# A change to a kernel

A Trainium2 kernel in raw Bass. Each change is traced through the code before it is run; then its result is given, and at the end why.

## The inputs

From the reference program:

~~~python
D_MODEL = 1024
BATCH = 1
SEQ = 256
DEPTH = 1
MEM_TOKENS = 256
EPS = 1e-6
MLA_HEADS = 8
MLA_NOPE = 64
MLA_ROPE = 32
MLA_V = 64
MLA_Q_RANK = 256
MLA_KV_RANK = 128
ROPE_BASE = 10000.0
Q_BLOCK = 128
HY_WIDTH = D_MODEL - MLA_HEADS * MLA_V
HY_ORDER = 2
HY_DIRS = 2
HY_BANDS = 16
HY_EMB = 1 + 2 * HY_BANDS
HY_FFN = 64
HY_TARGET = 1e-2
HY_FAST_PCT = 0.3
HY_SLOW_PCT = 1.5
OFF_Q = 0
OFF_KV = OFF_Q + MLA_Q_RANK
OFF_KR = OFF_KV + MLA_KV_RANK
OFF_HY = OFF_KR + MLA_ROPE
IN_COLS = OFF_HY + 3 * HY_WIDTH
MEM_HEADS = 4
MEM_HEAD_DIM = D_MODEL // MEM_HEADS
N_GROUPS = 4
EXPERTS_PER_GROUP = 8
TOP_K_IN_GROUP = 2
D_EXPERT = 256
D_MIX = D_MODEL
D_LRU = D_MIX // 2
D_ATTN = D_MIX - D_LRU
N_LRU_BLOCKS = 8
LRU_BLOCK = D_LRU // N_LRU_BLOCKS
CONV_WIDTH = 4
LRU_C = 8.0
N_HEADS = 8
HEAD_DIM = D_ATTN // N_HEADS
MOBA_BLOCK = 256
MOBA_TOPK = 3
Q_CHUNK = 32
REL_BUCKETS = 32
REL_MAX_DIST = 128
N_EXPERTS = N_GROUPS * EXPERTS_PER_GROUP
EXPERT_TOPK = 2
MOE_ROWS = 128
N_MOD = 6
def setup_inputs(seed=0):
    out = dict(first_inputs(seed))
    for name, value in second_inputs(seed + 1).items():
        if name != "x":
            out[name + "_2"] = value
    return out
def setup_inputs(seed=0):
    import zlib
    import numpy as np
    out = dict(_drawn_inputs(seed))
    spreads = {}
    factors = {'q_norm_g': 2.975,
     'hy_freq': 5.737,
     'attn_out_g': 3.166,
     'hy_out_g': 2.954,
     'cross_norm_g': 8.0,
     'mem_norm_g': 5.685,
     'ffn_norm_g': 3.702,
     'b_route_group': 7.656,
     'b_route_expert': 4.25,
     'final_norm_g': 20.798,
     'b_ada_2': 3.617,
     'conv_b_2': 8.0,
     'w_gate_a_2': 3.259,
     'b_gate_a_2': 64.0,
     'b_gate_x_2': 23.312,
     'rel_bias_2': 2.814,
     'norm_lru_g_2': 94.589,
     'norm_attn_g_2': 79.118,
     'ln1_b_2': 2.69,
     'b_router_group_2': 38.42,
     'b_router_expert_2': 60.756,
     'ln2_b_2': 2.76}
    for name, (base, spread) in spreads.items():
        noise = np.random.default_rng([zlib.crc32(name.encode()), seed]).standard_normal(out[name].shape)
        drawn = base * np.exp(spread * noise) if base else spread * noise
        out[name] = __import__('jax').numpy.asarray(drawn.astype(out[name].dtype))
    for name, factor in factors.items():
        out[name] = (out[name] * factor).astype(out[name].dtype)
    return out
~~~

## The kernel

This version passes the check below. Parts that the changes do not touch are left out, as marked.

~~~python
import itertools
from contextlib import ExitStack
import concourse.bass as bass
import numpy as np
from concourse import mybir
F32 = mybir.dt.float32
F32R = mybir.dt.float32r
I32 = mybir.dt.int32
ALU = mybir.AluOpType
ACT = mybir.ActivationFunctionType
AXX = mybir.AxisListType.X
P = 128
S = 256
D = 1024
KD = D // P
# ... lines 16 to 24 left out
NE = G * EPG
FE = 256
NPAIR = 2 * S
WIN = {1: 32, 2: 64}
PAD = 64
SORTED = NPAIR + PAD
NX = {b: NPAIR // w for b, w in WIN.items()}
XSTART, XEXPERT, XCOUNT, XRANK = NE, NE + 16, NE + 32, NE + 40
RING = 4
# ... lines 34 to 73 left out
    put("iota", np.tile(np.arange(NPAIR), (P, 1)))
# ... lines 75 to 88 left out
    scale = (NOPE + ROPE) ** -0.5
# ... lines 90 to 201 left out
def two_blocks(nc, A, out):
    ctx = ExitStack()
    with ctx:
# ... lines 205 to 207 left out
        def sem(name):
            if name not in made:
                made[name] = ctx.enter_context(nc.semaphore(name))
            return made[name]
# ... lines 212 to 238 left out
        def T(name, rows=P):
            return tab[0:rows, TAB_AT[name]:TAB_AT[name] + dict(TABS)[name]]
        def C(name, k=0, w=1, rows=P):
            return col[0:rows, COL_AT[name] + k:COL_AT[name] + k + w]
        ident, ones, stack = T("ident"), T("ones"), T("stack")
# ... lines 244 to 285 left out
        gu_sb = area(at, 512)
# ... lines 287 to 296 left out
        y_high, y_low, y_gated = area(at + 1024, 512), area(at + 1536, 512), area(KD * SORTED + NPAIR, 512)
        onto = {1: three(area(at + 2560, 512), 2), 2: three(area(KD * SORTED, 512), 2)}
        listed, listed_x = [area(at + 3072 + 64 * q, 64).rearrange("p (e c) -> p e c", c=2) for q in range(2)]
        hb_x = {b: three(area(at + 3456, 2 * w), 2) for b, w in WIN.items()}
        y_last, y_last_low = area(at + 5632, 512), area(at + 6144, 512)
        turn_x, cur = area(at + 3200, 64), three(area(at + 3296, 4), 2)
# ... lines 303 to 334 left out
        def full(last, stage, j=0):
            last.then_inc(sem(f"bank_full{place(stage, j)[0]}"), 1)
# ... lines 337 to 340 left out
        def free(last, stage, j=0):
# ... lines 342 to 353 left out
        def vacated(sp, i):
# ... lines 355 to 357 left out
            for b, m in enumerate(MOE_AT):
                if m <= prev < m + RUNG[b]:
                    sp.wait_ge(sem(f"down_done{b + 1}"), prev - m + 1 + (RUNG[b] < NE and prev - m >= RING))
# ... lines 361 to 365 left out
        def R(ap):
            return bass.AP(rounded[ap.tensor.name], ap.offset, ap.ap)
# ... lines 368 to 374 left out
        def high(act, name, chunks):
            arrived(act, name)
            for c in chunks:
# ... lines 378 to 385 left out
                nc.scalar.activation(R(h), w, ACT.Copy).then_inc(sem("w_high"), 1)
        def low(dve, name, chunks):
            for c in chunks:
                dve.wait_ge(sem("w_high"), chunks_to(name, c))
                w, h = part_at(name, c)
                nc.vector.tensor_tensor(R(w), w, R(h), ALU.subtract).then_inc(sem("w_low"), 1)
# ... lines 392 to 437 left out
        def _(sp):
# ... lines 439 to 441 left out
            def experts(b):
# ... lines 443 to 448 left out
                first = RING
                if b == 0:
                    first = 3 * RING
# ... lines 452 to 459 left out
                    for e in range(RING + 1, first):
# ... lines 461 to 464 left out
                        sp.wait_ge(sem("down_done1"), last_user + 1)
                        sp.dma_start(ring[:, slot(base + q), GU:SLOT], w[e, :, GU:SLOT]).then_inc(sem(f"slot_down{q}"), 16)
                with sp.Fori(first, NE - RING + 1, RING) as e0:
                    for r in range(RING):
# ... lines 469 to 471 left out
                        sp.wait_ge(sem(f"gu_done{b + 1}"), e0 + (r - RING + 1))
                        sp.dma_start(ring[:, s, 0:GU], src[:, 0:GU]).then_inc(sem(f"slot_full{s}"), 16)
                        sp.wait_ge(sem(f"down_done{b + 1}"), e0 + (r - RING + 1))
# ... lines 475 to 477 left out
                if b == 1:
# ... lines 479 to 482 left out
                    sp.wait_ge(sem("down_done2"), NE - RING + 1)
                    sp.dma_start(ring[:, slot(base), GU:SLOT], src[:, GU:SLOT]).then_inc(sem("slot_down0"), 16)
                n = sp.value_load(tabi[0:1, XCOUNT:XCOUNT + 1], min_val=0, max_val=NX[b + 1] - 1)
                sp.wait_ge(sem(f"down_done{b + 1}"), NE - RING + 2)
# ... lines 487 to 522 left out
        def _(pe):
# ... lines 524 to 602 left out
            def hyena_tok(third):
                for j in range(2):
                    ready(pe, f"hy{third}", j)
                for t in range(TT):
                    ps = take(pe, f"hyT{third}", t)
                    for i in range(4):
                        last = tr(ps[:, i * P:(i + 1) * P], conv_t[:, i, t * P:(t + 1) * P], ident)
# ... lines 610 to 657 left out
            def ada_col(i):
# ... lines 659 to 662 left out
                for a, n in enumerate(parts):
# ... lines 664 to 666 left out
                    if a + 1 < len(parts):
                        mm(ps[:, 256:512], ident, T("iota")[:, 0:256], start=True, stop=True)
# ... lines 669 to 683 left out
            for j, srcs in ((0, (lat[:, :, 0:P], lat[:, :, P:QR])), (1, (lat[:, :, QR:QR + KVR], krb))):
                ps = take(pe, "latT", j)
                for a, src in enumerate(srcs):
                    for t in range(TT):
                        last = tr(ps[:, a * S + t * P:a * S + (t + 1) * P], src[:, t, :], ident)
# ... lines 689 to 725 left out
            def probs_T(stage, src):
                ps = take(pe, stage)
                for kt in range(TT):
                    for t in range(TT):
                        last = tr(ps[:, kt * S + t * P:kt * S + (t + 1) * P], src[:, t, kt * P:(kt + 1) * P], ident)
# ... lines 731 to 765 left out
            for j in range(4):
                ps = take(pe, "mixT", j)
                src, c = (AO, 2 * j) if j < 2 else (Z, 2 * j - 4)
                for a in range(2):
                    for t in range(TT):
                        pe.wait_ge(sem("normed"), upto(NORMS, "ao_n" if j < 2 else "z_n", t))
                        last = tr(ps[:, a * S + t * P:a * S + (t + 1) * P], src[:, t, (c + a) * P:(c + a + 1) * P], ident)
# ... lines 773 to 818 left out
            def moe(b):
# ... lines 820 to 841 left out
                acc = {}
                def start_sum(js):
                    for j in js:
                        acc[j] = take(pe, f"sct{b}", j)
                        mm(acc[j][:, :], ident if b == 1 else alpha, X[:, j // 2, (j % 2) * 512:(j % 2 + 1) * 512],
# ... lines 847 to 857 left out
                mm(ps[:, 0:NE], T("tri"), M12[:, 0, :], start=True, stop=True)
                mm(ps[:, NE:2 * NE], T("tri"), M12[:, 1, :], start=True, stop=False)
# ... lines 860 to 865 left out
                def gather(k, t):
                    for i, x in enumerate((xn_high, xn_low)):
                        last = mm(gx[k][:, :], R(x[:, t, k * P:(k + 1) * P]), R(sel[:, t, :]),
# ... lines 869 to 891 left out
                gu_bank, guT_bank, d_bank, list_bank = expert_banks(b)
                wide, gu_sum, sg, hb, xwin = expert_tiles(b)
# ... lines 894 to 896 left out
                def gate_up(xw, w):
                    if b == 2:
                        for k in range(KD):
                            for g in range(2):
                                o = k % 4 * 512 + g * 256
                                last = mm(gu_bank[g * wide:(g + 1) * wide, 0:256], xw[:, k, :], w[k // 4][:, o:o + 256],
                                          start=k == 0, stop=k == KD - 1)
                        return last
                    for k in range(KD):
                        g = wide * (k % sides)
                        last = mm(gu_bank[g:g + wide, :], xw[:, k, :], w[k // 4][:, k % 4 * 512:(k % 4 + 1) * 512],
                                  start=k < sides, stop=k >= KD - sides)
                    return last
                def gu_T():
                    for c in range(4 if b == 1 else 2):
                        last = tr(guT_bank[:, c * P:(c + 1) * P], gu_sb[:, c * P:(c + 1) * P], ident)
                    return last
                def down(w, hb=hb, d_bank=d_bank):
                    for f in range(2):
                        for half in range(2):
                            o = f * D + half * 512
                            g = 64 * half + 32 * f * (b == 1)
# ... lines 919 to 949 stand in the diff
                    return (r - 1) % RING if b == 1 and not (isinstance(e, int) and e < RING) else r
                def gate_arrived(e, r):
                    if b == 1 and isinstance(e, int) and e == RING:
                        pe.wait_ge(sem("fifth_gu"), 32)
                        return fifth_gu
                    q = rung(e, r)
                    i = base + r - (b == 1 and not (isinstance(e, int) and e < RING))
                    pe.wait_ge(sem(f"slot_full{slot(base + q)}"), (e - r) * (16 // RING) + 16 * (i // RING + 1))
                    return halves(ring[:, slot(base + q), :])
                def down_arrived(e, r):
                    if b == 1 and isinstance(e, int) and e == RING:
                        pe.wait_ge(sem("fifth_down"), 16)
                        return fifth_down
                    q = rung(e, r)
                    ahead = 16 * (NE // RING - (q == RING - 1)) if b == 2 else 0
                    more = 0 if b == 1 and r == 0 and not (isinstance(e, int) and e < RING) else 16
                    pe.wait_ge(sem(f"slot_down{q}"), (e - r) * (16 // RING) + more + ahead)
                    return ring[:, slot(base + q), GU:SLOT]
                def step(e, r, first=()):
                    if 1 not in first:
                        if isinstance(e, int) and e == 1:
                            ready(pe, f"slots{b}")
                        pe.wait_ge(sem(f"gu_sb{b}"), e)
                        gu_T().then_inc(sem(f"guT_done{b}"), 1)
                        if isinstance(e, int) and e == NE:
                            pe.wait_ge(sem("extra_x2"), 1)
                            slot_lists(b, list_bank).then_inc(sem("list2"), 1)
# ... lines 977 to 983 stand in the diff
                        pe.wait_ge(sem(f"xwin{b}"), e)
                    gate_up(xsT[:, :, 0:wide] if first_window else xwin[:, r % 2], gate_arrived(e, r)).then_inc(sem(f"gu_done{b}"), 1)
# ... lines 986 to 1017 stand in the diff
                    with pe.Fori(0, n) as j:
                        w = ring[:, slot(base + b - 1), :]
                        pe.wait_ge(sem(f"extra_x{b}"), j + b)
# ... lines 1021 to 1026 stand in the diff
                            slot_lists(b, gu_bank)
                        gu_T().then_inc(sem(f"extra_gT{b}"), 1)
                        pe.wait_ge(sem(f"extra_h{b}"), j + 1)
# ... lines 1030 to 1043 stand in the diff
            transposed("uT", XN, KD, "xn_u")
            ada(11)
            channel_out("xl", ["win0"], HT, low_x, banks_of("uT"))
            ada_col(10)
            ada_col(11)
# ... lines 1049 to 1133 left out
            for h in range(H1):
                pe.wait_ge(sem("a_norm"), TT * (h + 1))
                ps = take(pe, f"aT{h}")
                for c in range(3):
                    last = tr(ps[:, c * P:(c + 1) * P], prob2[:, h % 2, c * P:(c + 1) * P], ident)
# ... lines 1139 to 1163 left out
        def _(act):
# ... lines 1165 to 1180 left out
            def channel_evac(stage, dst, n, scale, bias=None, even=0):
                for j in range(even, n, 2):
                    ps = got(act, stage, j)
                    for a in range(2):
                        k = 2 * j + a
                        src = ps[:, a * S:(a + 1) * S]
                        if scale is None:
                            last = A_(dst[:, k, :], src, ACT.Copy)
                        elif bias is None:
                            last = A_(dst[:, k, :], src, ACT.Copy, scale=scale(k))
# ... lines 1191 to 1205 left out
            def decays(n, ts):
                for t in ts:
                    for d in range(2):
# ... lines 1209 to 1212 left out
                        A_(env[:, i % 2, :], dec[:, c:c + HW], ACT.Exp, scale=T("negt")[:, t:t + 1]
                           ).then_inc(sem("env"), 1)
            def high_evac(stage, dst, n, scale, bias=None):
                for j in (range(n) if isinstance(n, int) else n):
                    ps = got(act, stage, j)
                    for a in range(2):
                        k = 2 * j + a
                        src = ps[:, a * S:(a + 1) * S]
                        if scale is None:
                            last = A_(R(dst[:, k, :]), src, ACT.Copy)
                        elif bias is None:
                            last = A_(R(dst[:, k, :]), src, ACT.Copy, scale=scale(k))
                        else:
                            last = A_(R(dst[:, k, :]), src, ACT.Identity, scale=scale(k), bias=bias(k))
                    last.then_inc(sem("x_high"), 1)
            def copies(stage, dsts):
                for j, dst in enumerate(dsts):
                    ps = got(act, stage, j)
                    free(A_(dst, ps[:, :], ACT.Copy), stage, j)
            def spectra(n):
                copies(f"sp{n}", [k_c[n][:, 0, :], k_c[n][:, 1, :], k_s[n][:, 0, :], k_s[n][:, 1, :], k_c0[n]])
            def ada_evac(i):
                ps = got(act, f"ada{i}")
                free(A_(ada_sum(i), ps[:, :], ACT.Copy), f"ada{i}")
# ... lines 1237 to 1274 left out
            A_(latTb[:, 0, :], ps[:, 0:S], ACT.Copy, scale=C("q_norm_g", 0))
            free(A_(latTb[:, 1, :], ps[:, S:2 * S], ACT.Copy, scale=C("q_norm_g", 1)), "latT", 0)
            ps = got(act, "latT", 1)
            A_(latTb[:, 2, :], ps[:, 0:S], ACT.Copy, scale=C("kv_norm_g"))
            free(A_(latTb[:, 3, :], ps[:, S:2 * S], ACT.Copy), "latT", 1)
# ... lines 1280 to 1283 left out
            for j in range(4):
                ps = got(act, "uk", j)
                free(A_(KT[0:NOPE, 2 * j:2 * j + 2, :], three(ps[0:NOPE, :], 2), ACT.Copy), "uk", j)
# ... lines 1287 to 1297 left out
            for h in range(H1):
# ... lines 1299 to 1305 left out
                free(A_(probT[:, h % 2, :, :], three(ps[:, :], TT), ACT.Copy), f"pT{h}")
# ... lines 1307 to 1327 left out
            A_(KM[:, 4, :], ps[:, 0:S], ACT.Copy)
            free(A_(KM[:, 5, :], ps[:, S:2 * S], ACT.Copy), "mk", 2)
            for u in range(2):
# ... lines 1331 to 1333 left out
                free(A_(VM[:, 0, u * 512:(u + 1) * 512], ps[:, :], ACT.Copy), "mv", 2 * u)
# ... lines 1335 to 1362 left out
            A_(QX[:, 4, :], ps[:, 0:S], ACT.Copy)
            free(A_(QX[:, 5, :], ps[:, S:2 * S], ACT.Copy), "mq", 2)
            link(A_(idle, eps_2, ACT.Exp))
            def x_out(h):
                ps = got(act, f"xv{h}")
                A_(R(oT[:, 2 * h:2 * h + 2, :]), three(ps[:, :], 2), ACT.Copy).then_inc(sem("x_high"), 1)
            for h in range(XH):
# ... lines 1370 to 1379 left out
                if h >= 1:
# ... lines 1381 to 1383 left out
                    free(A_(probT[:, (h - 1) % 2, :, :], three(ps[:, :], TT), ACT.Copy), f"xT{h - 1}")
            ps = got(act, f"xT{XH - 1}")
            got(act, f"xv{XH - 3}")
            free(A_(probT[:, (XH - 1) % 2, :, :], three(ps[:, :], TT), ACT.Copy), f"xT{XH - 1}")
# ... lines 1388 to 1400 left out
            def moe(b):
# ... lines 1402 to 1405 left out
                if b == 2:
                    A_(alpha, ident, ACT.Copy, scale=ALPHA).then_inc(sem("diag2"), 1)
                channel_evac(f"rT{b}", HT, 4, gain, shift)
                A_(R(xn_high[:, 0, :]), XN[:, 0, :], ACT.Copy).then_inc(sem("xn_high"), 1)
                ps = got(act, f"rt{b}")
                free(A_(turned, ps[:, 0:S], ACT.Copy), f"rt{b}")
                A_(R(xn_high[:, 1, :]), XN[:, 1, :], ACT.Copy).then_inc(sem("xn_high"), 1)
                if b == 2:
                    for k in range(KD):
                        last = A_(diag2[:, k, :], ident, ACT.Copy, scale=mod[:, 40 + k:41 + k])
# ... lines 1416 to 1420 left out
                if b == 2:
                    for j in range(2):
                        ps = got(act, "g2r", j)
                        rows = slice(64 * j, 64 * j + 64)
                        free(A_(g2half[rows, :], ps[rows, :], ACT.Copy), "g2r", j)
                for k in range(0, KD, 2):
                    ps = got(act, f"gx{b}", k)
                    if shift is None:
                        last = A_(xsT[:, k, 0:NPAIR], ps[:, :], ACT.Copy, scale=gain(k))
# ... lines 1430 to 1432 left out
                if b == 1:
                    ps = got(act, "bias")
                    free(A_(brow[0:H1, :], ps[0:H1, :], ACT.Copy), "bias")
                    ready(act, "bias")
                    act.dma_start(bias_rows, brow[0:H1, :]).then_inc(sem("bias_out"), 16)
                gu_bank, guT_bank, d_bank, list_bank = expert_banks(b)
                wide, gu_sum, sg, hb, xwin = expert_tiles(b)
# ... lines 1440 to 1444 left out
                def silu(e):
                    act.wait_ge(sem("gsum1" if b == 1 else "guT_done2"), e + 1)
                    gate_silu().then_inc(sem(f"silu{b}"), 1)
                def evac_gu(e, first=False):
                    act.wait_ge(sem(f"gu_done{b}"), e + 1)
                    if not first:
                        act.wait_ge(sem(f"guT_done{b}"), e)
                    A_(gu_sb[:, 0:gu_cols], gu_bank[:, 0:gu_cols], ACT.Copy).then_inc(sem(f"gu_sb{b}"), 1)
                def weigh(e, i):
                    if b == 1:
                        act.wait_ge(sem("cur1"), e + 1)
                        act.wait_ge(sem("down_done1"), e + 1)
                    else:
                        act.wait_ge(sem("y_gated2"), e + 1)
                    high_part(i).then_inc(sem(f"y_high{b}"), 1)
                def high_part(i):
                    if b == 1:
                        return A_(R(y_high), d_bank[:, :], ACT.Copy, scale=cur[:, i, 1:2])
                    return A_(R(y_high), y_gated, ACT.Copy)
                for e in range(RING):
                    if e >= 1:
                        silu(e - 1)
# ... lines 1467 to 1480 stand in the diff
                    weigh(NE - 1, 1)
                    act.wait_ge(sem("y_gated2"), NE + 1)
                    A_(R(y_last), y_gated, ACT.Copy).then_inc(sem("y_high2"), 1)
                with act.If(n > 0):
                    with act.Fori(0, n) as j:
                        act.wait_ge(sem(f"extra_gu{b}"), j + 1)
                        A_(gu_sb[:, 0:gu_cols], gu_bank[:, 0:gu_cols], ACT.Copy).then_inc(sem(f"extra_gs{b}"), 1)
                        act.wait_ge(sem("extra_sum1" if b == 1 else "extra_gT2"), j + 1)
                        gate_silu().then_inc(sem(f"extra_s{b}"), 1)
                        if b == 1:
                            act.wait_ge(sem("extra_down1"), j + 2)
                        else:
# ... lines 1493 to 1501 stand in the diff
                if j % 2:
                    act.wait_ge(sem("f_gain"), j)
                square(HTf[:, 1536:2048], ps[:, :], ssq_f[:, j:j + 1])
            act.wait_ge(sem("mean"), MEANS.index((0, 0)) + 1)
            link(A_(HTf[:, 0:1024], X[:, 0, :], ACT.Square, bias=mean_z[0, 0], accum_out=ssq_z[0, 0]))
# ... lines 1507 to 1513 left out
            act.wait_ge(sem("bias_out"), 16)
# ... lines 1515 to 1556 left out
            A_(th[:, :, :], th[:, :, :], ACT.Sqrt).then_inc(sem("mult"), 1)
# ... lines 1558 to 1572 left out
            def attention_out(i):
# ... lines 1574 to 1577 left out
                A_(R(aoT[:, i, :]), ps[:, 0:S], ACT.Copy, scale=C("norm_attn_g_2", i)).then_inc(sem("x_high"), 1)
            act.wait_ge(sem("lru_out"), 1)
            for i in range(4):
                A_(R(loT[:, i, :]), hh[:, i, :], ACT.Copy, scale=C("norm_lru_g_2", i)).then_inc(sem("lo_g"), 1)
# ... lines 1582 to 1620 left out
            for u in range(2):
                ps = got(act, "sct2", 2 + u)
                A_(behind[:, u, 0:512], ps[:, :], ACT.Copy, accum_out=z[:, u:u + 1]).then_inc(sem("squares"), 1)
            deviation_of(3, 0)
            act.wait_ge(sem("squares"), squared[0] + 2)
            link(A_(z[:, 2:3], z[:, 0:1], ACT.Copy, scale=-1.0 / D))
            A_(mean_z[3, 1], z[:, 1:2], ACT.Identity, scale=-1.0 / D, bias=z[:, 2:3]).then_inc(sem("mean"), 1)
            act.wait_ge(sem("mean"), MEANS.index((3, 1)) + 1)
            for u in range(2):
                ps = got(act, "sct2", 2 + u)
# ... lines 1631 to 1636 left out
        def _(dve):
# ... lines 1638 to 1645 left out
            def norm_done(tag):
                order.append(tag)
                assert tuple(order) == tuple(n for n, _ in NORMS[:len(order)])
# ... lines 1649 to 1660 left out
            def channel_evac(stage, dst, n, scale, bias=None, even=1):
                for j in range(even, n, 2):
                    ps = got(dve, stage, j)
                    for a in range(2):
                        k = 2 * j + a
                        src = ps[:, a * S:(a + 1) * S]
                        if scale is None:
                            last = V.tensor_copy(dst[:, k, :], src)
                        elif bias is None:
# ... lines 1670 to 1674 left out
            def low_evac(stage, hi, dst, n, scale, bias=None, early=True):
                if not early:
                    got(dve, stage, n - 1)
                for j in (range(n) if isinstance(n, int) else n):
# ... lines 1679 to 1681 left out
                    for a in range(2):
                        k = 2 * j + a
                        src = ps[:, a * S:(a + 1) * S]
                        if scale is None:
                            last = V.tensor_tensor(R(dst[:, k, :]), src, R(hi[:, k, :]), ALU.subtract)
                        elif bias is None:
                            last = V.scalar_tensor_tensor(out=R(dst[:, k, :]), in0=src, scalar=scale(k), in1=R(hi[:, k, :]),
                                                          op0=ALU.mult, op1=ALU.subtract)
                        else:
                            link(V.tensor_scalar(dst[:, k, :], src, scale(k), bias(k), ALU.mult, ALU.add))
                            last = V.tensor_tensor(R(dst[:, k, :]), dst[:, k, :], R(hi[:, k, :]), ALU.subtract)
                    free(last, stage, j)
            def sine_argument(stage, bias, freq):
# ... lines 1695 to 1699 left out
                link(V.tensor_scalar(n, n, MAGIC, None, ALU.subtract))
# ... lines 1701 to 1704 left out
            def lru_scale():
                dve.wait_ge(sem("lam_one"), 1)
                link(V.tensor_scalar(den, one_y, 1.0, None, ALU.subtract))
                link(V.tensor_scalar(is0, den, 0.0, None, ALU.is_equal))
# ... lines 1709 to 1718 left out
            def latents():
# ... lines 1720 to 1724 left out
                kr, kc, ks = lat[:, :, QR + KVR:LAT], three(T("kcos"), TT), three(T("ksin"), TT)
# ... lines 1726 to 1748 left out
            def filter_parts(n, ts):
                for t in ts:
# ... lines 1751 to 1758 left out
                    free(V.scalar_tensor_tensor(out=filt_b, in0=ps[:, :], scalar=T("tmask")[:, t:t + 1],
# ... lines 1760 to 1763 left out
                    V.tensor_tensor(odd[n][:, t, :], filt_f, filt_b, ALU.subtract).then_inc(sem("parts"), 1)
# ... lines 1765 to 1799 left out
            qtab = T("qtab").unsqueeze(1).broadcast_to([P, 2, S])
# ... lines 1801 to 1805 left out
            def spectrum_product(n):
                for f in range(TT):
# ... lines 1808 to 1816 left out
                    V.tensor_tensor(spec_r[:, f, :], spec_r[:, f, :], prod[:, 0, :], ALU.subtract)
# ... lines 1818 to 1903 left out
            def x_out(h):
# ... lines 1905 to 1907 left out
                free(V.tensor_tensor(R(low_m[:, 2 * h:2 * h + 2, :]), three(ps[:, :], 2), R(oT[:, 2 * h:2 * h + 2, :]),
                                     ALU.subtract), f"xv{h}")
# ... lines 1910 to 1925 left out
            def first_hit(hit, values, cand, best, n):
                link(V.tensor_tensor(hit, values, best.unsqueeze(2).broadcast_to([P, TT, n]), ALU.is_equal))
                idx = T("g99" if n == G else "e99").unsqueeze(1).broadcast_to([P, TT, n])
                link(V.tensor_tensor(cand, hit, idx, ALU.mult))
                link(V.tensor_reduce(out=i1g, in_=cand, axis=AXX, op=ALU.min))
                link(V.tensor_tensor(hit, idx, i1g.unsqueeze(2).broadcast_to([P, TT, n]), ALU.is_equal))
            def rank_of_slot(b, slots_):
                w = WIN[b]
                for q in range(4):
                    last = V.tensor_scalar(ranked[b][:, q], slots_.unsqueeze(1).broadcast_to([P, P // w, w]), rank4[:, q:q + 1],
                                           None, ALU.is_equal)
# ... lines 1937 to 1941 left out
            def window(e, i, table=0):
                return dve.value_load(tabi[0:1, bass.ds(table + e, 1)] if not isinstance(e, int)
                                      else tabi[0:1, table + e:table + e + 1], min_val=0, max_val=NPAIR)
            def moe(b):
# ... lines 1946 to 1951 left out
                def split_low(t):
                    dve.wait_ge(sem("xn_high"), TT * (b - 1) + t + 1)
                    V.tensor_tensor(R(xn_low[:, t, :]), XN[:, t, :], R(xn_high[:, t, :]), ALU.subtract
# ... lines 1955 to 1978 left out
                V.tensor_tensor(m2, i2, m1, ALU.subtract).then_inc(sem("logits"), 1)
                V.tensor_tensor(cand4, lgg, gmx.unsqueeze(2).broadcast_to([P, TT, G]), ALU.subtract
# ... lines 1981 to 1988 left out
                link(V.tensor_tensor(starts, incl, counts, ALU.subtract))
# ... lines 1990 to 1995 left out
                iota = T("iota")
                for t in range(TT):
                    link(V.tensor_scalar(R(sel[:, t, :]), iota, pos1[:, t:t + 1], None, ALU.is_equal))
                    V.scalar_tensor_tensor(out=R(sel[:, t, :]), in0=iota, scalar=pos2[:, t:t + 1], in1=R(sel[:, t, :]),
                                           op0=ALU.is_equal, op1=ALU.add).then_inc(sem(f"sel{b}"), 1)
# ... lines 2001 to 2008 left out
                link(V.tensor_tensor(posm, posm, starts.unsqueeze(1).broadcast_to([P, TT, NE]), ALU.subtract))
                link(V.tensor_tensor(prod4, M_both, posm.unsqueeze(1).broadcast_to([P, 2, TT, NE]), ALU.mult))
                link(V.reduce_sum(rank4, prod4.rearrange("p k t e -> p (k t) e"), AXX))
                V.tensor_tensor(pairs[:, :, :, 0].rearrange("p (k t) e -> p k t e", k=2), M_both,
                                T("negt").unsqueeze(1).unsqueeze(3).broadcast_to([P, 2, TT, NE]), ALU.mult)
                V.tensor_tensor(pairs[:, :, :, 1], M_both.rearrange("p k t e -> p (k t) e"),
                                w_both.unsqueeze(2).broadcast_to([P, 4, NE]), ALU.mult)
                def sorted_out(k):
                    ps = got(dve, f"gx{b}", k)
                    if shift is None:
# ... lines 2019 to 2024 left out
                rank_of_slot(b, iota[:, 0:WIN[b]]).then_inc(sem("lists"), 1)
# ... lines 2026 to 2029 left out
                wide, gu_sum, sg, hb, xwin = expert_tiles(b)
# ... lines 2031 to 2044 left out
                def x_window(e, i):
                    s = window(e, i)
                    dve.wait_ge(sem(f"gu_done{b}"), e - 1)
                    V.tensor_copy(xwin[:, i], xsT[:, :, bass.ds(s, wide)]).then_inc(sem(f"xwin{b}"), 1)
                def to_slots(e, i, first=False, lists=listed, column=None):
                    if not first:
                        dve.wait_ge(sem(f"to_tokens{b}"), e - 1)
# ... lines 2052 to 2058 stand in the diff
                def y_rest(i):
                    if b == 2:
                        return V.tensor_tensor(R(y_low), y_gated, R(y_high), ALU.subtract)
                    return V.scalar_tensor_tensor(out=R(y_low), in0=d_bank[:, :], scalar=cur[:, i, 1:2], in1=R(y_high),
                                                  op0=ALU.mult, op1=ALU.subtract)
                def low_part(e, i):
                    if b == 2:
                        dve.wait_ge(sem("down_done2"), e + 1)
                        gated(i).then_inc(sem("y_gated2"), 1)
                    dve.wait_ge(sem(f"y_high{b}"), e + 1)
                    y_rest(i).then_inc(sem(f"y_low{b}"), 1)
                gu_bank, guT_bank, d_bank, list_bank = expert_banks(b)
                def gate_sum():
                    return V.reduce_sum(three(gu_sum, 4),
                                        guT_bank[:, :].rearrange("p (c g w) -> p c w g", c=4, g=P // wide), AXX)
                def times_up(to):
# ... lines 2075 to 2088 stand in the diff
                n = NX[b]
                slots = T("iota")[r, 0:n].unsqueeze(2).broadcast_to([1, n, NE])
                def each(v):
                    return v.unsqueeze(1).broadcast_to([1, n, NE])
                def extra_counts():
# ... lines 2094 to 2097 left out
                    link(V.tensor_tensor(xe1, xi1, x1, ALU.subtract))
                def extra_slots():
# ... lines 2100 to 2102 left out
                    link(V.tensor_tensor(tm, slots, each(xe1), ALU.subtract))
# ... lines 2104 to 2114 left out
                def extra_experts():
                    link(V.tensor_tensor(mk, mk, each(T("eid")[r, :]), ALU.mult))
# ... lines 2117 to 2122 left out
                for e in range(2 * RING):
                    if e >= 1:
                        hidden(e - 1, e == 1)
                        x_window(e + 1, (e + 1) % 2)
# ... lines 2127 to 2132 left out
                    elif e == RING + 3:
# ... lines 2134 to 2136 left out
                        if b == 2:
                            rank = dve.value_load(tabi[0:1, XRANK:XRANK + 1], min_val=0, max_val=S)
                            ex = dve.value_load(tabi[0:1, XEXPERT:XEXPERT + 1], min_val=0, max_val=NE - 1)
                            link(V.tensor_copy(turn_x[:, 0:wide], iota[:, bass.ds(rank, wide)]))
                            rank_of_slot(b, turn_x[:, 0:wide]).then_inc(sem("extra_x2"), 1)
                    if e >= 1:
                        to_slots(e - 1, (e - 1) % 2, e < 3)
                        low_part(e - 1, (e - 1) % 2)
                def experts(first, end):
                    with dve.Fori(first, end - RING + 1, RING) as e0:
                        for q in range(RING):
                            hidden(e0 + (q - 1))
# ... lines 2149 to 2159 stand in the diff
                    dve.wait_ge(sem("silu2"), NE + 1)
                    times_up(hb_x[2]).then_inc(sem("hb2"), 1)
                    to_slots(NE, 0, False, listed_x, ex)
                    low_part(NE - 1, 1)
                    dve.wait_ge(sem("y_low2"), NE)
                    dve.wait_ge(sem("down_done2"), NE + 1)
                    gated(0, list_bank).then_inc(sem("y_gated2"), 1)
# ... lines 2167 to 2173 stand in the diff
                        s = dve.value_load(tabi[0:1, bass.ds(XSTART + (b - 1) + j, 1)], min_val=0, max_val=NPAIR)
                        rank = dve.value_load(tabi[0:1, bass.ds(XRANK + (b - 1) + j, 1)], min_val=0, max_val=S - wide)
                        ex = dve.value_load(tabi[0:1, bass.ds(XEXPERT + (b - 1) + j, 1)], min_val=0, max_val=NE - 1)
                        V.tensor_copy(xwin[:, xi], xsT[:, :, bass.ds(s, wide)])
                        V.tensor_copy(turn_x[:, 0:wide], iota[:, bass.ds(rank, wide)]).then_inc(sem(f"cur{b}"), 1)
                        dve.wait_ge(sem(f"cur{b}"), j * 3 + (last_step + 2))
# ... lines 2180 to 2185 left out
                        slots_out(listed_x, list_bank if b == 1 else gu_bank).then_inc(sem(f"cur{b}"), 1)
                        dve.wait_ge(sem(f"cur{b}"), j * 3 + (last_step + 3))
                        V.tensor_copy(cur[:, xi, :], listed_x[:, bass.ds(ex, 1), :].rearrange("p e c -> p (e c)")
                                      ).then_inc(sem(f"cur{b}"), 1)
                        dve.wait_ge(sem(f"cur{b}"), j * 3 + (last_step + 4))
                        dve.wait_ge(sem(f"to_tokens{b}"), j + last_step)
                        V.tensor_scalar(R(onto[b][:, xi, :]), iota[:, 0:S], cur[:, xi, 0:1], None, ALU.is_equal)
                        dve.wait_ge(sem(f"extra_s{b}"), j + 1)
                        times_up(hb_x[b]).then_inc(sem(f"extra_h{b}"), 1)
                        if b == 2:
                            dve.wait_ge(sem("extra_down2"), j + 2)
# ... lines 2197 to 2204 stand in the diff
                if j % 2 == 0:
                    dve.wait_ge(sem("squares"), upto(SQUARES, "f", j))
                cols = slice((j % 2) * 512, (j % 2 + 1) * 512)
                if total is None:
                    last = V.tensor_tensor(X[:, j // 2, cols], ps[:, :], ROW[:, cols], ALU.mult)
# ... lines 2210 to 2224 left out
            dve.wait_ge(sem("rows"), 16)
# ... lines 2226 to 2236 left out
            block2_start(1, mv_[0][:, 1, 0:1], ALU.subtract)
            norm_done("xn_u")
            low(dve, "win0", (0,))
            idb = ident.unsqueeze(1).broadcast_to([P, KD, P])
            for j in range(4):
# ... lines 2242 to 2244 left out
                link(V.tensor_copy(R(HT[:, pair, :]), low_x[:, pair, :]))
                free(V.tensor_tensor(R(low_x[:, pair, :]), low_x[:, pair, :], R(HT[:, pair, :]), ALU.subtract), "uT", j)
# ... lines 2247 to 2287 left out
            dve.wait_ge(sem("mult"), 1)
# ... lines 2289 to 2299 left out
            def backwards(ap):
                step, n = ap.ap[-1]
                return bass.AP(ap.tensor, ap.offset + step * (n - 1), [*ap.ap[:-1], [-step, n]])
# ... lines 2303 to 2318 left out
            def attention_low(i):
# ... lines 2320 to 2322 left out
                free(V.scalar_tensor_tensor(out=R(ao_low[:, i, :]), in0=ps[:, 0:S], scalar=C("norm_attn_g_2", i),
                                            in1=R(aoT[:, i, :]), op0=ALU.mult, op1=ALU.subtract), f"ap{i}")
# ... lines 2325 to 2345 left out
            def gate_weights(u, c):
                arrived(dve, f"wp{u}")
                w, _ = part_at(f"wp{u}", c)
# ... lines 2349 to 2352 left out
            for i in range(4):
                last = V.scalar_tensor_tensor(out=R(lo_low[:, i, :]), in0=hh[:, i, :], scalar=C("norm_lru_g_2", i),
                                              in1=R(loT[:, i, :]), op0=ALU.mult, op1=ALU.subtract)
# ... lines 2356 to 2411 left out
            def mid_norm(t):
                dve.wait_ge(sem("rows"), 48)
# ... lines 2414 to 2432 left out
            dve.wait_ge(sem("rows"), 80)
            def last_norm(t, mean, sub):
                for u in range(2):
                    ps = got(dve, "sct2", 2 * t + u)
# ... lines 2437 to 2445 left out
            for u in range(2):
                ps = got(dve, "sct2", u)
# ... lines 2448 to 2450 left out
            last_norm(0, mv_[3][:, 0, 0:1], ALU.subtract)
# ... lines 2452 to 2455 left out
        def _(pool):
# ... lines 2457 to 2463 left out
            def rooted(tag):
                order.append(tag)
                assert tuple(order) == tuple(n for n, _ in ROOTS[:len(order)])
# ... lines 2467 to 2507 left out
            broadcast_row(ROW[:, 0:1024], "final_norm_g", D, "rows")
# ... lines 2509 to 2527 left out
def _padded(w, rows=P):
# ... lines 2529 to 2598 left out
~~~

## The check

Each version is built for the chip and then run in the instruction-level simulator with its race detector on. The run must end, and the outputs must be finite and agree with the reference within bounds. A version can fail by a data race, a semaphore race, a deadlock, NaN or inf, wrong values, a read of memory that it has not written, or a refusal by the build. The simulator fills memory that was never written with NaN and refuses most reads of bytes that still belong to an earlier tile.

## Change 1, to the kernel above

~~~diff
--- before.py
+++ after.py
@@ -919,31 +919,29 @@
                             last = mm(d_bank[g:g + wide, :], hb[:, f, :], w[:, o:o + 512],
                                       start=b == 1 or f == 0, stop=b == 1 or f == 1)
                     return last
-                def kept_warm(n):
-                    for _ in range(n):
-                        mm(gu_bank[:, 0:256], ident, T("iota")[:, 0:256], start=True, stop=True)
                 def last_to_tokens():
-                    pe.wait_ge(sem("y_high2"), NE + 1)
+                    i = 2 - b
+                    if b == 1:
+                        pe.wait_ge(sem("onto_last"), 1)
+                    pe.wait_ge(sem(f"y_high{b}"), NE - 1 + b)
                     for t in range(TT):
                         for h in range(2):
                             rows = slice(64 * h, 64 * h + 64)
-                            mm(acc[2 * t + h][:, :], R(onto[2][rows, 0, t * P:(t + 1) * P]), R(y_last[rows, :]),
+                            mm(acc[2 * t + h][:, :], R(onto[b][rows, i, t * P:(t + 1) * P]), R(y_last[rows, :]),
                                start=False, stop=False)
-                    pe.wait_ge(sem("y_low2"), NE + 1)
+                    pe.wait_ge(sem(f"y_low{b}"), NE - 1 + b)
                     for t in range(TT):
                         for h in range(2):
                             rows = slice(64 * h, 64 * h + 64)
-                            full(mm(acc[2 * t + h][:, :], R(onto[2][rows, 0, t * P:(t + 1) * P]), R(y_last_low[rows, :]),
-                                    start=False, stop=True), "sct2", 2 * t + h)
-                def to_tokens(i, end=False):
+                            full(mm(acc[2 * t + h][:, :], R(onto[b][rows, i, t * P:(t + 1) * P]), R(y_last_low[rows, :]),
+                                    start=False, stop=True), f"sct{b}", 2 * t + h)
+                def to_tokens(i):
                     for u in (y_high, y_low):
                         for t in range(TT):
                             for h in range(2):
                                 rows = slice(64 * h, 64 * h + 64)
                                 last = mm(acc[2 * t + h][:, :], R(onto[b][rows, i, t * P:(t + 1) * P]), R(u[rows, :]),
-                                          start=False, stop=end and u is y_low)
-                                if end and u is y_low:
-                                    full(last, f"sct{b}", 2 * t + h)
+                                          start=False, stop=False)
                     return last
                 base = MOE_AT[b - 1]
                 def rung(e, r):
@@ -977,7 +975,7 @@
                         if b == 1 and isinstance(e, int) and e < 3:
                             start_sum((2, 3) if e == 1 else (0, 1))
                         elif b == 1:
-                            for _ in range(1 if isinstance(e, int) else 3):
+                            for _ in range(1 if isinstance(e, int) and e < unrolled else 3):
                                 mm(list_bank[:, 0:256], ident, T("iota")[:, 0:256], start=True, stop=True)
                     first_window = isinstance(e, int) and e == 0
                     if not first_window:
@@ -986,32 +984,29 @@
                     if 0 not in first:
                         pe.wait_ge(sem(f"y_low{b}"), e - 1)
                         to_tokens(r % 2).then_inc(sem(f"to_tokens{b}"), 1)
-                    if isinstance(e, int) and e == NE:
-                        pe.wait_ge(sem("hb2"), NE)
-                        pe.wait_ge(sem("gu_sb2"), NE + 1)
-                        gu_T().then_inc(sem("guT_done2"), 1)
+                    if isinstance(e, int) and e == last_step:
+                        pe.wait_ge(sem(f"hb{b}"), e)
+                        pe.wait_ge(sem(f"gu_sb{b}"), e + 1)
+                        gu_T().then_inc(sem(f"guT_done{b}"), 1)
                     if 1 not in first:
                         pe.wait_ge(sem(f"hb{b}"), e)
                         if b == 1 and isinstance(e, int) and e == 1:
                             ready(pe, "bias")
                         down(down_arrived(e - 1, (r - 1) % RING)).then_inc(sem(f"down_done{b}"), 1)
                 unrolled = 2 * RING if b == 1 else RING
+                last_step = NE - 2 + b
+                looped = NE - RING * (2 - b)
                 for e in range(unrolled):
                     step(e, e % RING, ({0: (0, 1), 1: (0,)}).get(e, ()))
-                with pe.Fori(unrolled, NE - RING + 1, RING) as e0:
+                with pe.Fori(unrolled, looped - RING + 1, RING) as e0:
                     for r in range(RING):
                         step(e0 + r, r)
-                last_step = NE - 2 + b
-                if b == 2:
-                    step(NE, 0)
+                for e in range(looped, last_step + 1):
+                    step(e, e % RING)
                 pe.wait_ge(sem("routed"), b)
                 n = pe.value_load(tabi[0:1, XCOUNT:XCOUNT + 1], min_val=0, max_val=NX[b] - 1)
-                if b == 2:
-                    pe.wait_ge(sem("hb2"), NE + 1)
-                    down(down_arrived(NE, 0), hb_x[2], list_bank).then_inc(sem("down_done2"), 1)
-                else:
-                    pe.wait_ge(sem("gu_sb1"), last_step + 1)
-                    gu_T().then_inc(sem("guT_done1"), 1)
+                pe.wait_ge(sem(f"hb{b}"), last_step + 1)
+                down(down_arrived(last_step, last_step % RING), hb_x[b], list_bank).then_inc(sem(f"down_done{b}"), 1)
                 pe.wait_ge(sem(f"y_low{b}"), last_step)
                 to_tokens(b - 1).then_inc(sem(f"to_tokens{b}"), 1)
                 with pe.If(n > 0):
@@ -1021,6 +1016,7 @@
                         pe.wait_ge(sem(f"extra_w{b}"), j * 16 + 16)
                         gate_up(xwin[:, b - 1], halves(w)).then_inc(sem(f"extra_gu{b}"), 1)
                         if b == 1:
+                            pe.wait_ge(sem("y_low1"), NE)
                             slot_lists(b, list_bank)
                         pe.wait_ge(sem(f"extra_gs{b}"), j + 1)
                         if b == 2:
@@ -1030,14 +1026,7 @@
                         down(w[:, GU:SLOT], hb_x[b]).then_inc(sem(f"extra_down{b}"), 1)
                         pe.wait_ge(sem(f"extra_d{b}"), j * (b + 1) + (b + 1))
                         to_tokens(b - 1).then_inc(sem(f"to_tokens{b}"), 1)
-                if b == 2:
-                    last_to_tokens()
-                else:
-                    pe.wait_ge(sem("hb1"), last_step + 1)
-                    down(down_arrived(last_step, last_step % RING)).then_inc(sem("down_done1"), 1)
-                    kept_warm(4)
-                    pe.wait_ge(sem("y_low1"), last_step + 1)
-                    to_tokens(last_step % 2, True)
+                last_to_tokens()
             moe(1)
             occupy("xl", 0, 4)
             ada(10)
@@ -1467,14 +1456,27 @@
                     evac_gu(e, e == 0)
                     if e >= 1:
                         weigh(e - 1, (e - 1) % 2)
-                with act.Fori(RING, NE - RING + 1, RING) as e0:
+                looped = NE - RING * (2 - b)
+                with act.Fori(RING, looped - RING + 1, RING) as e0:
                     for r in range(RING):
                         silu(e0 + (r - 1))
                         evac_gu(e0 + r)
                         weigh(e0 + (r - 1), (r - 1) % 2)
+                for e in range(looped, NE - 1):
+                    silu(e - 1)
+                    evac_gu(e)
+                    weigh(e - 1, (e - 1) % 2)
+                if b == 1:
+                    silu(NE - 2)
+                    evac_gu(NE - 1)
                 act.wait_ge(sem("routed"), b)
                 n = act.value_load(tabi[0:1, XCOUNT:XCOUNT + 1], min_val=0, max_val=NX[b] - 1)
                 silu(NE - 1)
+                if b == 1:
+                    weigh(NE - 2, 0)
+                    act.wait_ge(sem("cur1"), NE)
+                    act.wait_ge(sem("down_done1"), NE)
+                    A_(R(y_last), list_bank[:, :], ACT.Copy, scale=cur[:, 1, 1:2]).then_inc(sem("y_high1"), 1)
                 if b == 2:
                     evac_gu(NE)
                     silu(NE)
@@ -1493,9 +1495,6 @@
                             act.wait_ge(sem("extra_d2"), j * 3 + 1)
                         high_part(0).then_inc(sem(f"extra_d{b}"), 1)
                 link(A_(idle, eps_2, ACT.Sqrt))
-                if b == 1:
-                    act.wait_ge(sem("to_tokens1"), n + NE - 1)
-                    weigh(NE - 1, (NE - 1) % 2)
             moe(1)
             for j in range(4):
                 ps = got(act, "sct1", j)
@@ -2052,7 +2051,7 @@
                     V.tensor_copy(cur[:, i, :], lists[:, bass.ds(e if column is None else column, 1), :].rearrange("p e c -> p (e c)")
                                   ).then_inc(sem(f"cur{b}"), 1)
                     dve.wait_ge(sem(f"cur{b}"), e + 1)
-                    V.tensor_scalar(R(onto[b][:, i, :]), iota[:, 0:S], cur[:, i, 0:1], None, ALU.is_equal)
+                    return V.tensor_scalar(R(onto[b][:, i, :]), iota[:, 0:S], cur[:, i, 0:1], None, ALU.is_equal)
                 def gated(i, bank=None):
                     return V.scalar_tensor_tensor(out=y_gated, in0=(d_bank if bank is None else bank)[:, :], scalar=cur[:, i, 1:2], in1=g2half,
                                                   op0=ALU.mult, op1=ALU.mult)
@@ -2075,14 +2074,14 @@
                     if b == 1:
                         return V.tensor_tensor(to.rearrange("p a b -> p (a b)"), sg, gu_sum[:, 2 * wide:4 * wide], ALU.mult)
                     return V.tensor_tensor(to, three(sg, 2), up_of(guT_bank), ALU.mult)
-                def hidden(e, first=False):
+                def hidden(e, first=False, to=hb):
                     if b == 1:
                         dve.wait_ge(sem("guT_done1"), e + 1)
                         gate_sum().then_inc(sem("gsum1"), 1)
                     dve.wait_ge(sem(f"silu{b}"), e + 1)
-                    if not first:
+                    if not first and to is hb:
                         dve.wait_ge(sem(f"down_done{b}"), e)
-                    times_up(hb).then_inc(sem(f"hb{b}"), 1)
+                    times_up(to).then_inc(sem(f"hb{b}"), 1)
                 r = slice(0, 1)
                 c1, s1, x1, xi1, xe1 = counts[r, :], starts[r, :], nx[r, :], xincl[r, :], xex[r, :]
                 mk, tm, mb = mk8[b][r], tm8[b][r], mk8b[b][r]
@@ -2149,11 +2148,11 @@
                             x_window(e0 + (q + 1), (q + 1) % 2)
                             to_slots(e0 + (q - 1), (q - 1) % 2)
                             low_part(e0 + (q - 1), (q - 1) % 2)
-                experts(2 * RING, NE)
-                hidden(NE - 1)
+                experts(2 * RING, NE - RING * (2 - b))
                 last_step = NE - 2 + b
                 xi = b - 1
                 if b == 2:
+                    hidden(NE - 1)
                     to_slots(NE - 1, 1)
                     dve.wait_ge(sem("list2"), 1)
                     link(slots_out(listed_x, list_bank))
@@ -2167,7 +2166,20 @@
                     dve.wait_ge(sem("y_high2"), NE + 1)
                     V.tensor_tensor(R(y_last_low), y_gated, R(y_last), ALU.subtract).then_inc(sem("y_low2"), 1)
                 else:
-                    to_slots(NE - 1, 1)
+                    for e in range(NE - RING, NE - 1):
+                        hidden(e - 1)
+                        x_window(e + 1, (e + 1) % 2)
+                        to_slots(e - 1, (e - 1) % 2)
+                        low_part(e - 1, (e - 1) % 2)
+                    hidden(NE - 2)
+                    to_slots(NE - 2, 0)
+                    hidden(NE - 1, to=hb_x[1])
+                    low_part(NE - 2, 0)
+                    to_slots(NE - 1, 1).then_inc(sem("onto_last"), 1)
+                    dve.wait_ge(sem("bias_out"), 16)
+                    dve.wait_ge(sem("y_high1"), NE)
+                    V.scalar_tensor_tensor(out=R(y_last_low), in0=list_bank[:, :], scalar=cur[:, 1, 1:2], in1=R(y_last),
+                                           op0=ALU.mult, op1=ALU.subtract).then_inc(sem("y_low1"), 1)
                 dve.wait_ge(sem(f"gu_done{b}"), last_step + 1)
                 with dve.If(extras > 0):
                     with dve.Fori(0, extras) as j:
@@ -2197,8 +2209,6 @@
                             gated(xi).then_inc(sem("extra_d2"), 1)
                         dve.wait_ge(sem(f"extra_d{b}"), j * (b + 1) + b)
                         y_rest(xi).then_inc(sem(f"extra_d{b}"), 1)
-                if b == 1:
-                    low_part(last_step, last_step % 2)
             moe(1)
             def gained(j, total=None):
                 ps = got(dve, "sct1", j)
~~~

### Trace

1. Hunks in order, with NE=32 and RING=4.
   - PE `last_to_tokens` is generalised to both blocks. It uses `onto[b]` index 2-b, `y_last`, `y_last_low`, and semaphores `y_high{b}`, `y_low{b}`, `onto_last`.
   - `to_tokens` loses `end`; `kept_warm` goes.
   - The warm-up count in `list_bank` depends on `e < unrolled`.
   - The early `gu_T` of the last step now serves both blocks.
   - PE `Fori` is shortened to `looped` (28 for b=1, 32 for b=2), then unrolled. The last down writes `list_bank` from `hb_x[b]`.
   - PE extras wait `y_low1 >= 32` before `slot_lists`. The tail is `last_to_tokens()`.
   - ACT loop is shortened and its tail unrolled, with a new `y_last` write. The late `weigh` and its `to_tokens1` wait are removed.
   - DVE: `to_slots` returns its instruction, `hidden` gets `to`, the tail is unrolled, `y_last_low` is written for b=1, and the final `low_part` is removed.

2. Coverage of experts, b=1. PE does `range(8)`, then Fori(8, 25, 4) covers 8..27, then 28..31 = `last_step`. ACT does 0..3, Fori(4, 25, 4) covers 4..27, then e=28,29,30 do `silu(27..29)`, `evac_gu(28..30)`, `weigh(27..29)`. Then come `silu(30)`, `evac_gu(31)`, `silu(31)`, `weigh(30, 0)` and `y_last`. Each index occurs once.
   DVE: `experts(8, 28)` ends with `hidden(26)`, `x_window(28)`, `to_slots(26)`, `low_part(26)`. The tail e=28..30 gives `hidden` 27..29, windows 29..31, and slots and low parts 27..29. Then 30 and 31 follow by hand. No gap or repeat. For b=2, `looped` is 32, PE's range(32, 33) is `step(32, 0)`, and ACT's range(32, 31) is empty. Block 2 is therefore as before, with `hidden(NE - 1)` merely moved into the branch.

3. Do integer arguments take another branch in the ring functions? For e=28, r=0 `rung` gives 3, as with a register e. `e == RING` hits only at 4, inside `range(8)`. `down_arrived(31, 3)` gives q=2 and waits 28*4+16=128 on `slot_down2`. The condition `not (isinstance(e, int) and e < RING)` makes both forms equal.

4. Deadlock at the tail? PE step 31 needs `gu_sb1 >= 31` (`evac_gu(30)`), `xwin1 >= 31` (window 31, at DVE's e=30) and `y_low1 >= 30` (`low_part(29)`, same iteration). It then waits `hb1 >= 31`, which is `hidden(30)`. That needs `guT_done1 >= 31`, already issued in step 31, `silu1 >= 31`, and `down_done1 >= 30`, given by step 30.
   `gu_sb1 >= 32` is `evac_gu(31)`, after `silu(30)`, needing `gu_done1 >= 32`, raised earlier in step 31. `gu_T` then makes `guT_done1` 32 and `down` of 30 makes `down_done1` 31.
   DVE: `to_slots(30, 0)` needs `to_tokens1 >= 29`, given at step 30. `hidden(31, to=hb_x[1])` needs `guT_done1` 32 and `silu1` 32, and ACT reaches `silu(31)` before any wait on `down_done1`. PE then passes `hb1 >= 32` and `down_done1` becomes 32. ACT waits `cur1 >= 32`, raised by `to_slots(31, 1)` after `low_part(30)`, whose `y_high1 >= 31` is `weigh(30, 0)`. The chain runs through.

5. Does `routed`, awaited by ACT before `silu(31)`, hang on something now later? Its increment is in left-out lines. The DVE routing visible in the first eight experts comes well before the tail, and the wait held the same place before `silu(NE - 1)`.

6. `list_bank` as target of down 31. Earlier writers are warm-up matmuls on the same PE; the Trainium skill's TensorE page states that matmuls start and complete in program order. Readers: ACT after `down_done1 >= 32`, then DVE after `y_high1 >= 32`. They cannot overlap on the bank, which the PSUM page makes an error even for two reads. The next writer in extras stands behind `pe.wait_ge(sem("y_low1"), NE)`, and without extras `last_to_tokens` waits the same value before later stages. For b=1, g = 0, 32, 64, 96 with start=True each, so all 128 partitions are written before reading.

7. `d_bank` and `guT_bank`. Down 30 overwrites `d_bank` after `y_low1 >= 30`. The extras' down follows `y_low1 >= 31`. `gu_T` of 31 follows `hb1 >= 31`, so `gate_sum(30)` has read the bank; the extras' `gu_T` follows `hb1 >= 32`.

8. Removed wait: `act.wait_ge(sem("to_tokens1"), n + NE - 1)` kept `y_high` from being overwritten while extras read it. Expert 31 now uses `y_last`, so that need has gone. `weigh(30, 0)` overwrites `y_high` after `down_done1 >= 31`, and PE issues that down after `to_tokens` of 29. Extras rewrite `y_high` after a gate-up which PE issues behind `to_tokens(0)` of expert 30.

9. `onto` and `cur`. Slot 1 is written by `to_slots(31, 1)` after `to_tokens1 >= 30`, the read by expert 29. Extras use index xi=0, so `onto[1][:, 1]` and `cur[:, 1]` survive to `last_to_tokens`, which reads index 2-1=1. `onto_last` orders PE explicitly. `cur[:, 0]` is rewritten in extras after DVE has seen `y_high1 >= 31`.

10. `hb_x[1]` is written without a `down_done1` wait. It has no earlier visible reader in this block. Extras rewrite it after `extra_s1`, which depends on extra matmuls behind down 31. Weights: extras use slot base+0, last used by expert 29 (rung 0), whose down is number 30. SP waits `NE - RING + 2` = 30. Later slot reuse follows left-out lines whose visible bound, `prev - m + 1 + ...`, still matches expert numbers.

11. Semaphore counts: `to_tokens1` is 30 after step 31 and 31 after expert 30, matching `j + last_step`. `cur1` is 32 before extras, matching 33 next. `y_low1` and `y_high1` rise singly, each from one engine. ACT's `extra_down1` wait of j+2 is unaltered, and any initial increment lies in unseen lines.

12. New bytes in block 1: `y_last` at+5632..6144 and `y_last_low` at+6144..6656. Block 2 already uses both, with `R()`, so space and rounding alias are fine. Who else owns them in block 1? `brow`'s place is not printed; DVE waits `bias_out >= 16` before writing `y_last_low`, which suggests the overlap lies there. ACT writes `y_last` with no such wait, so an overlap with `brow` there would be a race, but no printed line shows one. Visible block-1 tiles near end at about at+3584; `xwin` is unseen. Readers of both finish before `full(..., "sct1")`.

13. Operands: the DVE instruction has one PSUM tensor and one SBUF tensor, with a [P,1] scalar of SBUF. ACT copies with a pointer scale as `high_part` does. `last_step` and `unrolled` are bound before the closures run. `hb` as a default argument follows the `expert_tiles` line.

14. Sums: `start_sum` opens four banks. Every later matmul has start=False, and the final low matmul per bank carries stop and `full` exactly once, b=1 now as b=2.

15. No fault follows from printed lines. The riskiest access is ACT's block-1 write to `y_last`, whose neighbours are hidden; for the `list_bank` reuse, `pe.wait_ge(sem("y_low1"), NE)` closes it. The version is expected to pass, with a data race on the new area as the main remaining risk.

Verdict before the run: it passes the check (chance of passing: 77 in 100).

### Result

The version passed the check. It also gave the right result on a Trainium2 chip.

## Why change 1 passed

A near version failed with a data race:

~~~text
RaceCondition: Single-core race (core 0)
READ(arena_r) without proper synchronization with prior op WRITE(arena_r) which is DVE instruction #575, but this READ is only synchronized with DVE instructions through #574.
Prior Instruction I-6728 : DVE TensorScalarPtr wait:S[cur1]>=32 out=[dt.float32r@arena_r_set+12032:[[17408, 128], [1, 256]]] in=[dt.float32@tab_set+448:[[1392, 128], [1, 256]], dt.float32@arena_set+12514:[[17408, 128], [1, 1]]] op0=AluOpType.is_equal reverse0=False op1=AluOpType.bypass reverse1=False apply_transpose=False is_tensor_scalar_addr=False is_scalar_tensor_tensor=False is_tensor_tensor_scan=False negate_second_output=False 
[cut]
~~~

From that version to this one:

~~~diff
--- before.py
+++ after.py
@@ -922,4 +922,6 @@
                 def last_to_tokens():
                     i = 2 - b
+                    if b == 1:
+                        pe.wait_ge(sem("onto_last"), 1)
                     pe.wait_ge(sem(f"y_high{b}"), NE - 1 + b)
                     for t in range(TT):
@@ -2050,5 +2052,5 @@
                                   ).then_inc(sem(f"cur{b}"), 1)
                     dve.wait_ge(sem(f"cur{b}"), e + 1)
-                    V.tensor_scalar(R(onto[b][:, i, :]), iota[:, 0:S], cur[:, i, 0:1], None, ALU.is_equal)
+                    return V.tensor_scalar(R(onto[b][:, i, :]), iota[:, 0:S], cur[:, i, 0:1], None, ALU.is_equal)
                 def gated(i, bank=None):
                     return V.scalar_tensor_tensor(out=y_gated, in0=(d_bank if bank is None else bank)[:, :], scalar=cur[:, i, 1:2], in1=g2half,
@@ -2174,5 +2176,5 @@
                     hidden(NE - 1, to=hb_x[1])
                     low_part(NE - 2, 0)
-                    to_slots(NE - 1, 1)
+                    to_slots(NE - 1, 1).then_inc(sem("onto_last"), 1)
                     dve.wait_ge(sem("bias_out"), 16)
                     dve.wait_ge(sem("y_high1"), NE)
~~~

The weakest point is the first high-part matmul of `last_to_tokens` in block 1, which reads `onto[1][:, 1]`. Its wait `y_high1 >= 32` does not cover that buffer's writer. ACT raises `y_high1` after `cur1 >= 32` and `down_done1 >= 32`. DVE raises `cur1` to 32 on the `tensor_copy` into `cur`, before the `is_equal` that fills `onto`. ACT and PE can therefore run on while that write is pending. The lines that order it are `to_slots(NE - 1, 1).then_inc(sem("onto_last"), 1)` and `pe.wait_ge(sem("onto_last"), 1)`.

The near version lacks exactly these lines and the `return` they need. Its message names I-6728: DVE, `wait:S[cur1]>=32`, `op0=AluOpType.is_equal`, 256 columns out. The reader is synchronized only through #574, one short of #575. The cut message does not name the reader; likely it is PE's first high-part matmul, and #574 likely the copy that raises `cur1`.

In the kernel before the change, PE waited `y_low1 >= last_step + 1` before either pass, and DVE's `low_part` followed `to_slots`. Splitting the waits per pass removed that cover. The deciding rule comes from the code and the message: a semaphore covers only what its chain of increments follows.

The trace in hindsight. The forecast was right. Step 9 decided it with "`onto_last` orders PE explicitly", though it did not show that `y_high1` alone misses the `onto` write, and step 15 ranked other places as riskiest.

Step 4, "before any wait on `down_done1`", is false: `weigh(29, 1)` waits `down_done1 >= 30` earlier on ACT; step 30 meets it. Step 12, "Visible block-1 tiles near end at about at+3584", is false: `hb_x[1]` is 2*32 wide and ends at at+3520; at+3584 is the end of `hb_x[2]`.

Steps 5, 10, 11 and 12 leaned on left-out lines. The simulator pass settles the `y_last` overlap doubt for the race detector; the chip's right result is separate evidence.

To carry over. When one wait ahead of two passes is split into a wait per pass, check for every operand of the earlier pass that its writer precedes the increment now awaited. A semaphore raised from an earlier instruction of the same engine does not cover the next one.
